# A change to a kernel

A Trainium2 kernel in raw Bass. Each change is traced through the code before it is run; then its result is given, and at the end why.

## The inputs

From the reference program:

~~~python
D_MODEL = 1024
BATCH = 1
SEQ = 128
DEPTH = 2
DEC_BATCH = 1
DEC_SEQ = 128
PAST_LEN = 128
GRID_W = 64
ROPE_BASE = 10000.0
HEAD_DIM = 64
A_HEADS = 6
A_KV_HEADS = 2
A_GROUP = A_HEADS // A_KV_HEADS
WINDOW = 128
WBLK = 128
B_HEADS = 4
NA_KH = 8
NA_KW = 16
C_HEADS = 6
C_Q_RANK = 256
C_KV_RANK = 128
C_NOPE = 64
C_ROPE = 32
C_V = 64
MIX_W = (A_HEADS + B_HEADS + C_HEADS) * HEAD_DIM
IN_WIDTHS = (A_HEADS * HEAD_DIM, A_KV_HEADS * HEAD_DIM, A_KV_HEADS * HEAD_DIM,
             B_HEADS * HEAD_DIM, B_HEADS * HEAD_DIM, B_HEADS * HEAD_DIM,
             C_Q_RANK, C_KV_RANK, C_ROPE)
IN_COLS = sum(IN_WIDTHS)
HEAD_SCALE = HEAD_DIM ** -0.5
C_SCALE = (C_NOPE + C_ROPE) ** -0.5
QBLK = 128
N_EXPERTS = 64
TOP_K = 6
MOE_GROUPS = 8
MOE_TOPK_GROUPS = 4
D_EXPERT = 256
D_SHARED = 256
ROUTED_SCALE = 2.5
MOE_BLK = 128
NEG = -1e30
EPS = 1e-6
kernel_name = "hybrid_dit_prefix_step"
~~~

The reference program's inputs, by name, type and shape:

~~~text
x_prompt: float32 [1, 128, 1024]
x_sample: float32 [1, 128, 1024]
cache_a_k: float32 [1, 2, 128, 2, 64]
cache_a_v: float32 [1, 2, 128, 2, 64]
cache_b_k: float32 [1, 2, 128, 4, 64]
cache_b_v: float32 [1, 2, 128, 4, 64]
cache_c_kv: float32 [1, 2, 128, 128]
cache_c_krope: float32 [1, 2, 128, 32]
c: float32 [1, 1024]
c_ctx: float32 [1024]
norm1_g: float32 [2, 1024]
norm2_g: float32 [2, 1024]
w_ada: float32 [2, 1024, 6144]
b_ada: float32 [2, 6144]
w_in: float32 [2, 1024, 1824]
a_sink: float32 [2, 6]
b_rpb: float32 [2, 4, 15, 31]
c_q_norm_g: float32 [2, 256]
c_w_uq: float32 [2, 256, 576]
c_kv_norm_g: float32 [2, 128]
c_w_ukv: float32 [2, 128, 768]
w_out: float32 [2, 1024, 1024]
router_w: float32 [2, 1024, 64]
router_bias: float32 [2, 64]
exp_w_gate: float32 [2, 64, 1024, 256]
exp_w_up: float32 [2, 64, 1024, 256]
exp_w_down: float32 [2, 64, 256, 1024]
sh_w_gate: float32 [2, 1024, 256]
sh_w_up: float32 [2, 1024, 256]
sh_w_down: float32 [2, 256, 1024]
final_norm_g: float32 [1024]
~~~

## The kernel

This version passes the check below. Parts that the changes do not touch are left out, as marked.

~~~python
from contextlib import ExitStack
import numpy as np
import concourse.bass as bass
from concourse import mybir
F32 = mybir.dt.float32
BF16 = mybir.dt.bfloat16
I32 = mybir.dt.int32
ALU = mybir.AluOpType
ACT = mybir.ActivationFunctionType
AX = mybir.AxisListType
P = 128
DEPTH, D, T = 2, 1024, 128
# ... lines 13 to 39 left out
LOOP = 10
# ... lines 41 to 56 left out
def chunk_loads():
    loads = [(part, i, e) for i, (kind, u) in enumerate(ORDER) if u < STATIC for part in PARTS for e in range(FEW[kind])]
    for i, (kind, u) in enumerate(ORDER):
        if i == LOOP:
# ... lines 61 to 66 left out
def spent(n):
    part, i, e = LOADS[n]
    return (LOOP - 0.5 if i < 0 else i, PARTS.index(part))
# ... lines 70 to 72 left out
    place, before, holds = [], [], {}
# ... lines 74 to 132 left out
def backbone(nc, I, consts, skew, rows, O):
    y_prompt, y_sample, new_ak, new_av, new_bk, new_bv, new_ckv, new_kr = O
    ctx = ExitStack()
    with ctx:
# ... lines 137 to 265 left out
        ps = ctx.enter_context(nc.psum_tensor("ps", [P, 8, 512], F32))
# ... lines 267 to 309 left out
        names = ("open_t", "xt_c", "ctanh", "csilu", "half_mm", "half_d", "first_sq", "ada_mm", "ada_c", "ada_t", "ada_add", "win_mm", "mod", "sq", "ssq", "ms", "zl_mm", "rs", "rdiag", "rs_mm",
# ... lines 311 to 316 left out
                 "tt", "sa", "y0", "y1", "ya", "yb", "added", "x2",
                 "htn", "x2_t", "x2_sq", "x2g", "fin_a", "cval")
        S = {n: sem("s_" + n) for n in names}
# ... lines 320 to 421 left out
        def _(sp):
# ... lines 423 to 468 left out
            for l in range(DEPTH):
                w_in, w_out = I["w_in"][l], I["w_out"][l]
                es = entries[l]
                for i, ent in enumerate(es):
# ... lines 473 to 476 left out
                    if i < NSLOT and l:
                        had = [LOADS[j] for c, j in LAST.items()
                               if c < RCH and chunk_of(l - 1, j) // (SLOT // CHUNK) == q]
                        for part, signal in (("gate", "gl"), ("up", "gu"), ("down", "y1")):
                            steps = [step for p_, step, e in had if p_ == part]
                            if steps:
                                sp.wait_ge(S[signal], done - (STEPS - 1 - max(steps)))
# ... lines 484 to 555 left out
                def steps_done(i):
                    if i < 0:
                        return done + LOOP
                    return (before_loop if i < LOOP else done) + (i + 1)
                sp.wait_ge(S["plan"], l + 1)
                for i, (kind, u) in enumerate(ORDER):
                    if i == LOOP:
                        sp.wait_ge(S["more"], l + 1)
                        again = sp.value_load(xpairs[0:1, 0:1], min_val=1, max_val=XP_MAX)
                        with sp.Fori(0, again) as x:
                            e = [sp.value_load(xexp[0:1, bass.ds(2 * x + (AGAIN + q), 1)], min_val=0, max_val=E - 1)
                                 for q in range(2)]
                            for part in PARTS:
# ... lines 569 to 571 left out
                                sp.wait_ge(S[used_by[part]], x + ((x + 15) >> 4) + (done + LOOP - 1))
# ... lines 573 to 680 left out
        def _(pe):
# ... lines 682 to 709 left out
            def squares_of(k, b):
                for g in range(NG):
                    o = (k % 4) * 256 + g * T
                    last = pe.matmul(ps[:, b, 2 * g:2 * g + 2], wide[:, k // 4, o:o + T], ones[:, 0:2],
                                     start=(k == 0 and g == 0), stop=(k == KD - 1), skip_group_check=True)
# ... lines 715 to 796 left out
            for l in range(DEPTH):
# ... lines 798 to 992 left out
                def norm2_of(k):
# ... lines 994 to 1000 left out
                    for t in range(NG):
                        last = pe.matmul(ps[:, 1, t * E:(t + 1) * E], x1g[:, k, t * T:(t + 1) * T], w_router[:, k, :],
                                         start=(k == 0 and t == 0), stop=(k == KD - 1), skip_group_check=True)
# ... lines 1004 to 1016 left out
                for t in range(NG):
                    for c in range(KD):
                        pe.matmul(ps[:, 2 + 2 * t + c // 4, (c % 4) * P:(c % 4 + 1) * P], x1g[:, c, t * T:(t + 1) * T],
                                  ident, start=(c % 4 == 0), stop=False, is_transpose=True, skip_group_check=True)
                pe.wait_ge(s_shift, 32 * (l + 1))
                for t in range(NG):
                    pe.wait_ge(S["root"], 2 * l + t + 1)
                    for h in range(2):
                        last = pe.matmul(ps[:, 2 + 2 * t + h, :], root[:, t, :],
                                         shift_rows.rearrange("p (c g n) -> p g c n", c=KD, g=NG)[:, t, 4 * h:4 * h + 4, :],
                                         start=False, stop=True, skip_group_check=True)
                    last.then_inc(S["h2_s"], 1)
                pe.wait_ge(S["mask"], l + 1)
                pe.matmul(ps[:, 6, 0:E], tbl[:, C_UP:C_UP + P], mask[:, 0, :], start=True, stop=True)
                pe.matmul(ps[:, 6, E:2 * E], tbl[:, C_UP:C_UP + P], mask[:, 1, :], start=True, stop=False)
                pe.matmul(ps[:, 6, E:2 * E], ones[:], mask[:, 0, :], start=False, stop=True)\
                    .then_inc(S["pos_mm"], 1)
                for i in range(NG):
                    last = pe.matmul(ps[0:E, 7, 0:2], mask[:, i, :], ones[:, 0:2], start=(i == 0), stop=(i == 1))
                last.then_inc(S["cnt_mm"], 1)
                def order_experts():
                    pe.wait_ge(S["key"], l + 1)
                    pe.matmul(ps[0:E, 7, 64:128], ones[0:E, 0:E], kdiag[:], start=True, stop=True)\
                        .then_inc(S["key_mm"], 1)
                def list_experts():
                    pe.wait_ge(S["ohr"], l + 1)
                    pe.matmul(ps[0:1, 7, 128:128 + E], tbl[0:E, C_PART:C_PART + 1], ohr[:], start=True, stop=True)\
                        .then_inc(S["xid_mm"], 1)
                def slots_by_expert():
                    for i in range(4):
                        src = (pos1 if i < 2 else we)[:, i % 2, :]
                        last = pe.transpose(ps[0:E, 6, i * T:(i + 1) * T], src, ident)
                    last.then_inc(S["exp_t"], 1)
                def slots_by_unit():
                    pe.wait_ge(S["exp_c"], l + 1)
                    for i in range(4):
                        last = pe.matmul(ps[:, 7, i * E:(i + 1) * E], by_expert[:, i * T:(i + 1) * T], ohr[:],
                                         start=True, stop=True)
                    last.then_inc(S["unit_mm"], 1)
                def shared_gate_up(t):
                    pe.wait_ge(s_shared, 48 * l + 48)
                    pe.wait_ge(S["htn"], l + 1)
                    for k in range(KD):
                        last = pe.matmul(ps[:, 7, :], ht[:, k, t * T:(t + 1) * T], sh_gate_up[:, :, k, :],
                                         start=(k == 0), stop=(k == KD - 1))
                    last.then_inc(S["sh_mm"], 1)
                def shared_by_feature():
                    for c in range(2):
                        last = pe.transpose(ps[:, 7, c * T:(c + 1) * T], act_[:, 1, c * P:(c + 1) * P], ident)
                    last.then_inc(S["sh_t"], 1)
                def shared_down():
                    pe.wait_ge(S["sht_c"], 2 * l + 2)
                    for c in range(KD):
                        for k in range(2):
                            last = pe.matmul(xview[:, c, :], sh_down[:, k, c * P:(c + 1) * P], sht[:, k, :],
                                             start=False, stop=(k == 1), skip_group_check=True)
                def count_units():
                    pe.wait_ge(S["nb"], l + 1)
                    pe.matmul(ps[0:XU, 7, 128:128 + 2 * E], nbb[:, 0:XU], tbl[0:E, C_CUM:C_CUM + 2 * E],
                              start=True, stop=True).then_inc(S["cum_mm"], 1)
                def units_by_expert():
                    pe.wait_ge(S["inr"], l + 1)
                    pe.transpose(ps[0:E, 7, 0:XU], inr[:], ident[0:XU, 0:XU]).then_inc(S["one_t"], 1)
                    pe.matmul(ps[:, 7, 64:64 + 2 * XU], ones[0:XU, :], diag[:], start=True, stop=True)\
                        .then_inc(S["one_t"], 1)
                def slots_beyond():
                    pe.wait_ge(S["oneh"], l + 1)
                    for i in range(4):
                        src = beyond[:, i * T:(i + 1) * T] if i < 2 else by_expert[:, i * T:(i + 1) * T]
                        last = pe.matmul(ps[:, 7, 256 + i * XU:256 + (i + 1) * XU], src, oneh[:], start=True, stop=True)
                    last.then_inc(S["ext_mm"], 1)
                def gather(G):
                    pe.wait_ge(S["sel"], G + 1)
                    yield
                    for b in range(2):
                        for c in range(4 * b, 4 * b + 4):
                            for t in range(NG):
                                last = pe.matmul(ps[:, 4 + b, (c % 4) * P:(c % 4 + 1) * P],
                                                 h2[:, t, c * P:(c + 1) * P], pick[:, t, :],
                                                 start=(t == 0), stop=(t == NG - 1))
                        last.then_inc(S["ga" if b == 0 else "gb"], 1)
                        yield
                def step(J, G, kind, i, extra=None, end=False):
                    w = SLOTS[kind]
                    def wait_for(part):
                        if extra is None:
                            for e in range(FEW[kind]):
                                n = load_of(part, i, e)
# ... lines 1105 to 1122 stand in the diff
                        for t in range(NG):
                            if b == 7 and i == SHARED[t]:
                                pe.wait_ge(S["sh_a"], 2 * l + t + 1)
                            if b == 7 and i == SHARED[t] + 1:
                                pe.wait_ge(S["sht_c"], 2 * l + t + 1)
                        if b == 7 and i == 0:
                            pe.wait_ge(S["plan"], l + 1)
                        if b == 7 and i == 1:
                            pe.wait_ge(S["units"], l + 1)
                        if b == 7 and i == PLAN + 1:
                            pe.wait_ge(S["inr"], l + 1)
                        if b == 7 and i == PLAN + 2:
                            pe.wait_ge(S["oneh"], l + 1)
                        if b == 7 and i == PLAN + 3:
                            pe.wait_ge(S["more"], l + 1)
                        for k in range(KD):
                            if k == 4 and b == 6 and i == 0:
                                pe.wait_ge(S["xgb"], G + 1)
                            for e in range(FEW[kind]):
                                last = pe.matmul(ps[w * e:w * (e + 1), b, 0:DE], xg[:, k, w * e:w * (e + 1)],
# ... lines 1143 to 1148 stand in the diff
                        g = gather(G + 1)
                        next(g)
                        next(g)
                    pe.wait_ge(S["sw"], G + 1)
                    pe.wait_ge(S["a"], J + 1)
                    for t in range(NG):
                        pe.transpose(ps[:, 7, t * T:(t + 1) * T], pickw[:, t, :], ident)
                    for c in range(2):
                        last = pe.transpose(ps[:, 7, 256 + c * P:256 + (c + 1) * P], act_[:, 0, c:DE:2], ident)
                    last.then_inc(S["tt"], 1)
                    if i == 0:
                        slots_by_expert()
                    if not end:
                        next(g)
                    pe.wait_ge(S["sa"], J + 1)
                    if end:
                        pe.wait_ge(s_last, 16 * FEW[kind] * (l + 1))
                    else:
                        wait_for("down")
                    for b in range(2):
                        if not end:
                            pe.wait_ge(S["xga" if b == 0 else "xgb"], G + 2)
                        if end and b == 1:
                            wait_for("down")
                        for k in range(2):
                            for e in range(FEW[kind]):
                                last = pe.matmul(ps[w * e:w * (e + 1), 4 + b, :],
                                                 sa[:, 256 + k * P + w * e:256 + k * P + w * (e + 1)],
                                                 down_of(chunk_of(l, load_of("down", i, e)))[:, k, b * 512:(b + 1) * 512],
                                                 start=(k == 0), stop=(k == 1))
                        last.then_inc(S["y0" if b == 0 else "y1"], 1)
                        if b == 0 and i == 0:
                            slots_by_unit()
                        if b == 0 and i == PLAN:
                            count_units()
                        if b == 0 and i == PLAN + 1:
                            units_by_expert()
                        if b == 0 and i == PLAN + 2:
                            slots_beyond()
                        if b == 0 and i == SHARED[0] - 1:
                            spread(2 * l + 2, 7)
# ... lines 1190 to 1199 stand in the diff
                next(g)
                order_experts()
                next(g)
                list_experts()
                for i in range(LOOP):
                    if i in SHARED[0:2]:
                        shared_gate_up(SHARED.index(i))
                    step(done + i, done + (i + l), ORDER[i][0], i)
                again = pe.value_load(xpairs[0:1, 0:1], min_val=1, max_val=XP_MAX)
                with pe.Fori(0, again) as x:
                    step(x + (done + LOOP), x + (done + (LOOP + l)), "D", -1, x + xdone)
# ... lines 1211 to 1216 stand in the diff
                    step(done + i, done + (i + l + 1), ORDER[i][0], i, end=(i == STEPS - 1))
                done = done + STEPS
            for i in range(4):
                pe.wait_ge(S["x2"], 4 * (DEPTH - 1) + i + 1)
                for t in range(NG):
                    for c in (2 * i, 2 * i + 1):
                        last = pe.transpose(ps[:, 4 + 2 * t + c // 4, (c % 4) * P:(c % 4 + 1) * P],
                                            xt[:, c, t * T:(t + 1) * T], ident)
                last.then_inc(S["x2_t"], 1)
        @block.scalar
        def _(act):
            own = [0]
            def then(ins):
                own[0] += 1
                ins.then_inc(s_act, 1)
                act.wait_ge(s_act, own[0])
            def squares(stream, at):
                for i in range(4):
                    act.wait_ge(stream, at + i + 1)
                    act.activation(wide[:].rearrange("p a b -> p (a b)")[:, i * 512:(i + 1) * 512],
                                   xt[:].rearrange("p a b -> p (a b)")[:, i * 512:(i + 1) * 512],
                                   ACT.Square).then_inc(S["sq"], 1)
            act.dma_start(ident, consts[:, C_ID:C_ID + P]).then_inc(s_const, 16)
            act.dma_start(vec_rows[V_C:V_C + KD, 0, :], I["c_ctx"].rearrange("(r p) -> r p", p=P)).then_inc(s_const, 16)
            act.dma_start(vec_rows[V_C + KD:V_B, 0, :], I["c"][0].rearrange("(r p) -> r p", p=P)).then_inc(s_const, 16)
            act.dma_start(vec_rows[V_B:V_N1, 0, :], I["b_ada"][0].rearrange("(r p) -> r p", p=P)).then_inc(s_vec, 16)
            act.dma_start(vec_rows[V_N1:V_N2, 0, :], I["norm1_g"][0].rearrange("(r p) -> r p", p=P)).then_inc(s_vec, 16)
            act.wait_ge(S["open_t"], VEC_TURNED)
            act.activation(ctanh[:].rearrange("p a b -> p (a b)"), ps[:, 6, 0:V_B], ACT.Tanh,
                           scale=0.5).then_inc(S["ctanh"], 1)
            act.wait_ge(s_x, 32)
            for t in range(NG):
                act.activation(ht[:].rearrange("p a b -> p (a b)")[:, t * D:(t + 1) * D], wide[:, t, :], ACT.Square,
                               accum_out=st[:, t:t + 1]).then_inc(S["first_sq"], 1)
            act.wait_ge(S["open_t"], X_TURNED + 1)
            act.activation(xt[:, 4:8, :], xview[:, 4:8, :], ACT.Copy).then_inc(S["xt_c"], 1)
            act.wait_ge(S["half_mm"], 3)
            act.dma_start(tbl[:, 0:C_ID], consts[:, 0:C_ID]).then_inc(s_const, 16)
            act.dma_start(tbl[:, C_ID + P:], consts[:, C_ID + P:]).then_inc(s_const, 16)
            done = xdone = 0
            for l in range(DEPTH):
                mod = modl[:, l]
                if l:
                    squares(S["x2"], 4 * (l - 1))
                act.wait_ge(S["hn"], 2 * l + 1)
                act.wait_ge(S["mod"], 2 * l + 1)
                for c in range(4, KD):
                    for g in range(NG):
                        last = act.activation(ht[:, c, g * T:(g + 1) * T], ht[:, c, g * T:(g + 1) * T], ACT.Identity,
                                              scale=gs1[:, c, g:g + 1], bias=mod[:, c, g:g + 1])
                last.then_inc(S["ht_a"], 1)
                act.wait_ge(S["zl_mm"], l + 1)
                for t in range(NG):
                    act.activation(wide[:, t, 0:CQ], ps[:, 4 * t + 3, O_CQ - 3 * NZ:O_CKV - 3 * NZ], ACT.Square,
                                   accum_out=st[:, t:t + 1])
                    last = act.activation(wide[:, t, CQ:CQ + CKV], ps[:, 4 * t + 3, O_CKV - 3 * NZ:O_KR - 3 * NZ],
                                          ACT.Square, accum_out=st[:, 2 + t:3 + t])
                last.then_inc(S["stat_a"], 1)
                for t in range(NG):
                    act.wait_ge(S["z_mm"] if t == 0 else S["win_mm"], l + 1 if t == 0 else NWIN * (l + 1))
                    act.activation(z[:, t, NZ:2 * NZ], ps[:, 4 * t + 1, 0:NZ], ACT.Copy).then_inc(S["z_a"], 1)
                act.wait_ge(S["lat_d"], l + 1)
                for t in range(NG):
                    act.activation(z[:, t, 3 * NZ:O_CQ], ps[:, 4 * t + 3, 0:O_CQ - 3 * NZ], ACT.Copy)
                    act.activation(z[:, t, O_KR:IN_COLS], ps[:, 4 * t + 3, O_KR - 3 * NZ:NZ], ACT.Copy)\
                        .then_inc(S["z_a"], 1)
                act.wait_ge(S["kcq_t"], 2 * l + 2)
                act.activation(ckvt[:].rearrange("p a b -> p (a b)"), ps[:, 1, 0:KEYT * T], ACT.Copy)\
                    .then_inc(S["kcq_c"], 1)
                for c in range(C_H):
                    act.wait_ge(S["kn_mm"], C_H // 2 * l + c // 2 + 1)
                    o = CN * (c % 2)
                    act.activation(kt[0:CN, :, 1 + B_H // 2 + c, :],
                                   ps[o:o + CN, 2 + c // 2, 0:KEYT * T].rearrange("p (i n) -> p i n", i=KEYT), ACT.Copy)\
                        .then_inc(S["kn_c"], 1)
                for n in range(1, NHS, 2):
                    act.wait_ge(S["qk_t"], NHS * l + n + 1)
                    copy_set(act, n, True)
                def probs(n):
                    t, h0, nh = score_groups[n]
# ... lines 1297 to 1344 left out
                def step(J, G, shared=None, end=False):
                    act.wait_ge(S["gl"], J + 1)
# ... lines 1347 to 1349 left out
                    act.wait_ge(S["tt"], J + 1)
                    act.activation(sa[:], ps[:, 7, :], ACT.Copy).then_inc(S["sa"], 1)
                    if not end:
# ... lines 1353 to 1358 left out
                    act.wait_ge(S["y1"], J + 1)
                    act.activation(ysb[:, 512:1024], ps[:, 5, :], ACT.Copy).then_inc(S["yb"], 1)
# ... lines 1361 to 1366 left out
                for i in range(SHARED[0], LOOP):
# ... lines 1368 to 1374 left out
                with act.Fori(0, again) as x:
                    step(x + (done + LOOP), x + (done + (LOOP + l)))
                done = again + done
                copy_second(done + (LOOP + l + 1))
                with act.Fori(LOOP, STEPS - 1) as r:
                    step(r + done, r + (done + (l + 1)))
                step(done + (STEPS - 1), done + (STEPS + l), end=True)
# ... lines 1382 to 1393 left out
        def _(dve):
# ... lines 1395 to 1477 left out
            for l in range(DEPTH):
# ... lines 1479 to 1529 left out
                def rotate(x, at, width, heads, signal=None):
# ... lines 1531 to 1539 left out
                    if signal is None:
                        then(last)
                    else:
                        last.then_inc(signal, 1)
# ... lines 1544 to 1783 left out
                def step(J, G, i, kind=None, u=None):
# ... lines 1785 to 1788 left out
                    dve.wait_ge(S["th"], J + 1)
                    dve.scalar_tensor_tensor(a1[:], th[:], 1.0, ps[:, 6, 0:DE], ALU.add, ALU.mult).then_inc(S["cval"], 1)
                    dve.wait_ge(S["cval"], J + 1)
                    dve.wait_ge(S["gu"], J + 1)
# ... lines 1793 to 1795 left out
                    dve.wait_ge(S["tt"], J + 1)
# ... lines 1797 to 1800 left out
                    dve.wait_ge(S["y0"], J + 1)
                    dve.tensor_copy(ysb[:, 0:512], ps[:, 4, :]).then_inc(S["ya"], 1)
# ... lines 1803 to 1817 left out
                for i, (kind, u) in enumerate(ORDER[1:LOOP] + (("D", AGAIN),)):
# ... lines 1819 to 1822 left out
                with dve.Fori(0, again) as x:
                    step(x + (done + LOOP), x + (done + (LOOP + l)), -1, "D", 2 * x + (AGAIN + 2))
                done = again + done
                G = done + (LOOP + l + 1)
                dve.wait_ge(S["gb"], G)
                dve.wait_ge(S["sw"], G)
                choose(*ORDER[LOOP])
                weigh(*ORDER[LOOP], G)
                copy_first(G)
                for i in range(LOOP, STEPS - 1):
# ... lines 1833 to 1885 left out
~~~

## The check

Each version is built for the chip and then run in the instruction-level simulator with its race detector on. The run must end, and the outputs must be finite and agree with the reference within bounds. A version can fail by a data race, a semaphore race, a deadlock, NaN or inf, wrong values, a read of memory that it has not written, or a refusal by the build. The simulator fills memory that was never written with NaN and refuses most reads of bytes that still belong to an earlier tile.

## Change 1, to the kernel above

~~~diff
--- before.py
+++ after.py
@@ -1105,18 +1105,22 @@
                                 pe.wait_ge(s_chunk[chunk_of(l, n)], landed(l, n))
                         else:
                             pe.wait_ge(s_xload[part], (extra + 1) * 32)
-                    def add(b):
-                        pe.wait_ge(S["ya" if b == 0 else "yb"], J + 1)
+                    def add(b, of, signal=False):
+                        pe.wait_ge(S["ya" if b == 0 else "yb"], of)
                         for c in range(4 * b, 4 * b + 4):
                             last = pe.matmul(xview[:, c, :], ysb[:, c * P:(c + 1) * P], sa[:, 0:NG * T],
-                                             start=(i == 0 and c % 2 == 0), stop=True, skip_group_check=True)
-                            if end and c % 2 == 1:
+                                             start=(i == 1 and c % 2 == 0), stop=True, skip_group_check=True)
+                            if signal and c % 2 == 1:
                                 last.then_inc(S["added"], 1)
+                    def add_step_before():
+                        add(0, J)
+                        add(1, J)
                     pe.wait_ge(S["xga"], G + 1)
                     if i:
                         pe.wait_ge(S["xgb"], G + 1)
                     for part, signal, b in (("gate", "gl", 6), ("up", "gu", 7)):
                         if end and b == 7:
+                            add_step_before()
                             for _ in range(WARM_LAST):
                                 pe.matmul(ps[:, 7, :], ident, tbl[:, 0:512], start=True, stop=True)
                         wait_for(part)
@@ -1143,6 +1147,8 @@
                                                  half_of(chunk_of(l, load_of(part, i, e)))[:, k, :],
                                                  start=(k == 0), stop=(k == KD - 1))
                         last.then_inc(S[signal], 1)
+                    if i and not end:
+                        add_step_before()
                     if i == SHARED[2]:
                         shared_down()
                     if not end:
@@ -1190,10 +1196,7 @@
                         if b == 0 and i in SHARED[0:2]:
                             shared_by_feature()
                         if end:
-                            add(b)
-                    if not end:
-                        add(0)
-                        add(1)
+                            add(b, J + 1, signal=True)
                 pe.wait_ge(S["h2"], 2 * l + 2)
                 g = gather(done + l)
                 next(g)
@@ -1211,6 +1214,8 @@
                 done, xdone = again + done, again + xdone
                 pe.wait_ge(S["xga"], done + (LOOP + l + 1))
                 pe.wait_ge(S["xgb"], done + (LOOP + l + 1))
+                pe.wait_ge(S["ya"], done + LOOP)
+                pe.wait_ge(S["yb"], done + LOOP)
                 for _ in gather(done + (LOOP + l + 1)):
                     pass
                 for i in range(LOOP, STEPS):
~~~

### Trace

1. The diff, hunk by hunk.
 - `add(b)` becomes `add(b, of, signal=False)`. It waits `ya`/`yb` at `of`, and the bank-clearing `start` moves from `i == 0` to `i == 1`. `added` now depends on `signal`.
 - `add_step_before()` is new. It adds both halves at count `J`, reading `ysb` and `sa[:, 0:256]` and writing `xview`.
 - In the end step it is called before the warm matmuls and the up matmuls.
 - In other steps with `i` nonzero it is called after gate/up and before `shared_down`, `gather(G+1)` and the `tt` transposes.
 - The adds at the tail of each non-end step go. The end step's own adds use `J + 1`.
 - After the `Fori`, waits on `ya` and `yb` at `done + LOOP` precede the repeated gather into banks 4 and 5.

2. Is every step added exactly once? Step 0 adds nothing. Step 1 adds step 0, and so on, so step 9 adds step 8. The first `Fori` trip has `i = -1`, which is truthy, and adds step 9. Trip x adds trip x-1. Step 10 adds the last trip. The end step adds its predecessor at `add_step_before()` and itself at `add(b, J + 1, signal=True)`. Every step is added once, in the old order.

3. Counts. With l = 0 and done = 0, step i = 1 has J = 1. DVE increments `ya` once per step, so step 0 brings it to 1, and `add(0, 1)` waits for 1. ACT does the same for `yb`. In the `Fori`, J = x + done + 10; trip 0 waits for 10, which step 9 supplies. With again = 3, done becomes 3 and step 10 has J = 13: ten steps plus three trips. The end step waits `J` and then `J + 1`. The new operands are sums of the same form as the former `J + 1`.

4. Accumulation bits. `xview[:, c, :]` is 256 fp32 columns, two per bank, evidently four banks, consistent with `c % 2` in the start rule. The first write is now in step 1: even c clears its bank, and odd c finds clear bits and overwrites. By the Trainium skill's page on PSUM, a matmul without `first_mm` overwrites where the bit is clear, so the first sum is correct. Could `shared_down`, with `start=False`, come before that clear? It needs `sht_c` at `2 * l + 2`, so both halves of the shared expert. Their copies follow `shared_by_feature` in two distinct steps, the first of them at 1 or later, since `SHARED[0] - 1` is itself a step. So `SHARED[2]` is above 1. Even in its own step, the add is issued first.

5. Does `sa` survive until the late read? ACT writes it only after `act.wait_ge(S["tt"], J + 1)`. PE issues `add_step_before()` of step J before the transposes carrying `tt`. The skill's page on TensorE says matmuls start and complete in program order, so `tt` at J + 1 means the reads of the old `sa` are finished. The add also needs the old `sa` to be written; PE waited `S["sa"]` in the previous step.

6. Does `ysb` survive? DVE overwrites columns 0:512 after `y0` at J + 1, ACT 512:1024 after `y1` at J + 1. Both increments sit on down matmuls queued behind the late add in a normal step, and behind the early add in the end step. That overwrite is ordered.

7. The removed tail adds also carried waits on `ya` and `yb`, which protected banks 4 and 5 while DVE and ACT read `ps[:, 4, :]` and `ps[:, 5, :]`. The next PE write there is `gather(G + 1)`, whose writes start at the second `next(g)`. In steps with `i` nonzero it comes after `add_step_before()`, so both counts have reached J. In step 0 of layer 1 the predecessor is the end step, whose adds waited `J + 1`. The end step has no gather; its down matmuls follow `add_step_before()`.

8. After the `Fori`, the repeated gather writes bank 4 before step 10's add. The last trip no longer waits for its own copies. With again = 3, `done + LOOP` is 13, the number of finished steps, so the two inserted waits cover exactly that trip. ACT and DVE make those increments from `y1` and `y0`, with nothing from the later gather, so no cycle forms.

9. Banks 6 and 7 are now written by the next gate/up before `ya`/`yb`. Bank 6: DVE reads it for `a1`, and PE waited `S["a"]` at J + 1. Bank 7: `ps[:, 7, :]` goes to `sa`, and PE waited `S["sa"]`. The small jobs left in bank 7 have their own guards before the next up: `units` at 1, `inr` at PLAN + 1, `oneh` at PLAN + 2, `more` at PLAN + 3, `sht_c` at SHARED[t] + 1. Step 0's expert transposes use bank 6, and `slots_by_unit` waits `exp_c`.

10. `shared_gate_up(t)` writes bank 7 before any of those in-step guards. For t = 0 the previous user is `spread(2 * l + 2, 7)`, and `htn` at l + 1 appears to be its consumer's signal. For t = 1, if `SHARED[1]` were `SHARED[0] + 1`, the `sht` copy could still be reading; the removed `ya`/`yb` waits might have hidden that. A planning job in the step before a shared one raises the same question. The definitions of `SHARED` and `PLAN` are left out, as are the copies, so this stays an open risk, with no fault shown.

11. Other reuse. `act_` is rewritten after `gu` of the next step, which sits behind the transposes. `th` is rewritten after the next `gl`, behind PE's wait on `a`. The chunk loads printed follow `gl`, `gu` and `y1`, whose positions did not move relative to the weight reads.

12. `added`: only the end step signals, at c = 1, 3, 5, 7, four per layer as before. Each increment follows both contributions to its bank, because the predecessor's add was issued earlier. Warm matmuls in bank 7 come after the previous step's `sa` wait.

13. Deadlock: the moved waits ask for a step's copies later than before. DVE and ACT make them after `y0` and `y1`, already issued, and nothing printed makes those copies wait for the next step's products.

14. Weighing: every printed hazard closes. The riskiest new access is the gather after the `Fori` into banks 4 and 5, closed by the added `pe.wait_ge(S["ya"], done + LOOP)` and its `yb` twin. The remaining doubt is bank 7 at `shared_gate_up`, dependent on unseen step numbers. The forecast is a pass.

Verdict before the run: it passes the check (chance of passing: 85 in 100).

### Result

The version passed the check. It also gave the right result on a Trainium2 chip.

## Why change 1 passed

A near version failed with a data race:

~~~text
PsumBankConflict: PSUM bank conflict (core 0): Activation READ(ps) and the earlier PE WRITE(ps) both use PSUM bank 5, partitions 0-31, and nothing orders them: the earlier instruction is PE instruction #1571 and engine Activation is only synchronized with PE instructions through #1562.
Prior Instruction I-4757 :  PE Matmult out=[dt.float32@ps_set+2560:[[4096, 128], [1, 128]]] in=[dt.float32@kt_buf_set:[[4608, 128], [1, 128]], dt.float32@attn_set+512:[[4576, 128], [1, 128]]] start_tensor_calc=True stop_tensor_calc=False tile_size=(128, 128) tile_position=(0, 0) 
[cut]
~~~

From that version to this one:

~~~diff
--- before.py
+++ after.py
@@ -1215,4 +1215,6 @@
                 pe.wait_ge(S["xga"], done + (LOOP + l + 1))
                 pe.wait_ge(S["xgb"], done + (LOOP + l + 1))
+                pe.wait_ge(S["ya"], done + LOOP)
+                pe.wait_ge(S["yb"], done + LOOP)
                 for _ in gather(done + (LOOP + l + 1)):
                     pass
~~~

The move takes away the tail of each ordinary step, `add(0)` and `add(1)`, and with it the waits on `ya` and `yb`. Those waits also held PE back while DVE and ACT copied `ps[:, 4, :]` and `ps[:, 5, :]`. Inside the steps with `i` nonzero that have a gather, `add_step_before()` runs before `gather(G + 1)` writes those banks; step 0 of layer 1 follows an end step, whose adds waited for `J + 1`. The repeated gather after the `Fori` has no such add before it. There `pe.wait_ge(S["ya"], done + LOOP)` and its `yb` twin count every finished step, the last trip included, after `done = again + done`.

The near version differs only by those two lines. Its message names a PE write at `ps_set+2560`; 2560 / 512 = 5, so column 0 of bank 5, with start true and stop false. That fits the gather's first matmul of its second half (c = 4, t = 0). PE #1571 is nine past #1562: eight bank 4 matmuls (four c, two t), then this one. The Activation read is likely the last trip's `act.activation(ysb[:, 512:1024], ps[:, 5, :], ACT.Copy)`, which is ordered only after `y1`, likely carried by #1562.

The deciding rule, from the message, is that accesses by two engines to one bank and the same partitions must be ordered. The Trainium skill's PSUM page gives the chip's form, per bank and 32-partition quadrant, with an error and wrong data. The near version on a chip: not run.

The trace in hindsight. Step 8 decided it: it picked the gather after the `Fori`, counted 13 for again = 3, and tied both waits to the last trip's copies. The near version's conflict in bank 5 confirms that place. Steps 2, 3, 4, 7 and 12 recount correctly: one add per step, a clear at i = 1, four `added` increments per layer. Steps 9, 10 and 11 rested partly on left-out lines; step 10 left bank 7 at `shared_gate_up` open because `SHARED` and `PLAN` are not printed. The pass settles that doubt for the simulator's check of this version, and the chip run gave the right result too.

To carry over. When a consumer that waits on copies out of PSUM is moved to a later step, find every PE write to those banks that now comes before it, including work issued between a loop and the next step, and check that a wait with the full count stands ahead of that write.
